# A change to a kernel

A Trainium2 kernel in Tile. Each change is traced through the code before it is run; then its result is given, and at the end why.

## The inputs

From the reference program:

~~~python
D_MODEL = 1024
BATCH = 1
SEQ = 256
DEPTH = 2
GRID_W = 64
CTX_LEN = 256
N_MIXERS = 3
CHUNK = 64
EPS = 1e-6
ALPHA = (2 * DEPTH) ** 0.25
BETA = (8 * DEPTH) ** -0.25
M_INNER = 2 * D_MODEL
M_HEADS = 4
M_DV = M_INNER // M_HEADS
M_DQK = M_DV // 2
M_CONV = 3
A_HEADS = 8
A_QLORA = 384
A_KVLORA = 256
A_DNOPE = 128
A_DROPE = 64
A_DV = 128
ROPE_BASE = 10000.0
Q_BLOCK = 128
G_HEADS = 4
G_DK = D_MODEL // (2 * G_HEADS)
G_DV = D_MODEL // G_HEADS
G_RANK = 16
G_TAU = 16.0
FFN_DIM = 2816
FFN_CONV = 3
kernel_name = "hybrid_mlstm_mla_gla_convffn_trunk"
~~~

The reference program's inputs, by name, type and shape:

~~~text
x: float32 [1, 256, 1024]
c: float32 [1, 1024]
ctx: float32 [1, 256, 1024]
c_ctx: float32 [1024]
ada_w: float32 [2, 1024, 6144]
ada_b: float32 [2, 6144]
ln_g: float32 [2, 2, 1024]
ln_b: float32 [2, 2, 1024]
ffn_w_in: float32 [2, 1024, 5632]
ffn_conv_w: float32 [2, 3, 2816]
ffn_conv_b: float32 [2, 2816]
ffn_w_out: float32 [2, 2816, 1024]
m_w_up: float32 [1, 1024, 2048]
m_conv_w: float32 [1, 3, 2048]
m_conv_b: float32 [1, 2048]
m_w_qk: float32 [1, 2048, 2048]
m_w_v: float32 [1, 2048, 2048]
m_w_gates: float32 [1, 2, 2048, 8]
m_b_gates: float32 [1, 2, 8]
m_w_og: float32 [1, 1024, 2048]
m_norm_g: float32 [1, 2048]
m_w_out: float32 [1, 2048, 1024]
a_w_dq: float32 [1, 1024, 384]
a_q_norm: float32 [1, 384]
a_w_uq: float32 [1, 384, 1536]
a_w_dkv: float32 [1, 1024, 320]
a_kv_norm: float32 [1, 256]
a_w_ukv: float32 [1, 256, 2048]
a_w_out: float32 [1, 1024, 1024]
g_w_qk: float32 [0, 1024, 1024]
g_w_v: float32 [0, 1024, 1024]
g_w_r: float32 [0, 1024, 1024]
g_w_a1: float32 [0, 2, 1024, 16]
g_w_a2: float32 [0, 2, 16, 512]
g_b_a: float32 [0, 2, 512]
g_norm_g: float32 [0, 1024]
g_w_out: float32 [0, 1024, 1024]
~~~

## The kernel

This version passes the check below. Parts that the changes do not touch are left out, as marked.

~~~python
import numpy as np
from contextlib import ExitStack
import concourse.bass as bass
import concourse.tile as tile
from concourse import mybir
F32 = mybir.dt.float32
F32R = mybir.dt.float32r
I32 = mybir.dt.int32
AF = mybir.ActivationFunctionType
ALU = mybir.AluOpType
AX = mybir.AxisListType
D = 1024
SEQ = 256
CTX = 256
T = SEQ + CTX
DEPTH = 2
GRID_W = 64
EPS = 1e-6
ALPHA = float((2 * DEPTH) ** 0.25)
F = 2816
NF = F // 128
H0 = 4
H1 = 8
DN, DR, DV = 128, 64, 128
ROPE_BASE = 10000.0
NEG = -1e30
CW = 1024
NB, NRAW, NU, NS = 3, 3, 31, 15
SUMS = 5
AHEAD = 8
QA, QB, QC = 2, 4, 6
PA, PB, PC = 0, 2, 4
VE = {1: (3, 0), 2: (3, 0), 3: (3, 0)}
ADA_U, ADA_T, ADA_Q, ADA_M, ADA_F = 1.4, 1.3, 1.6, 0.6, 1.25
NUP = 5
GROUPS = ((0, 2), (2, 4), (4, 6), (6, 8))
LOADS = [(c[0], int(c[1])) for c in "a0 r0 r1 x0 r2 a1 r3 r4 x1 a2 x2 x3 a3".split()]
STEPS = [(c[0], int(c[1])) for c in (
    "S0 W0 A0 D3 T0 D6 M0 W1 W2 S1 00 01 W3 W4 A1 03 T1 M1 02 04 10 11 S2 A2 12 T2 M2 13 14 21 "
    "S3 20 A3 24 T3 22 23 M3 31 32 33 34 30").split()]
TAIL = {"mout": 4, "aout": 7, "fout1": 6}
WIDE = {"mout": 5, "aout": 7, "fout1": 10}
YTAIL = 3
def _stat(w, m, kt0, nkt):
    k = w.shape[0] // 128
    a = w.reshape(k, 128, w.shape[1])[kt0:kt0 + nkt, :, m * 128:(m + 1) * 128]
    return a.transpose(1, 0, 2).reshape(128, nkt * 128)
def _mov(w, kt0, nkt):
    k = w.shape[0] // 128
    return w.reshape(k, 128, w.shape[1])[kt0:kt0 + nkt].transpose(1, 0, 2).reshape(128, -1)
def _plan():
    ids, order = {}, []
    def add(key, cols, wide=False):
        if key not in ids:
            ids[key] = (len(ids), cols)
        order.append((key, wide))
    for m in range(16):
        add(("up", m, 0), 1024)
    for s in range(4):
        for c in range(4):
# ... lines 61 to 68 left out
    add(("gates", 0, 0), 256)
    for h in range(H0):
        for j in range(4):
            for c in range(2):
                add(("qk", (h * 2 + j) if j < 2 else (8 + h * 2 + j - 2), c), 1024)
    for g in range(2):
        for k in range(16):
            add(("mout", 0, k), 1024, g == 1 and k >= 16 - WIDE["mout"])
    for p in range(NF):
        add(("fin0", p, 0), 1024)
# ... lines 79 to 83 left out
    for n in ("y21", "y22", "yt4"):
        for j in range(6):
            if (n, j) == ("yt4", 6 - YTAIL):
                for c, m in enumerate((3, 3, 2)):
                    add(("dkv", 0, c), m * 320)
            add((n, 0, j), cols[j], n == "yt4" and j >= 6 - YTAIL)
    for c in range(2):
        add(("ukn", 0, c), 1024, True)
    for c in range(2):
        add(("uv", 0, c), 1024, True)
    for c in range(4):
        add(("dq", 0, c), 768)
    for c, n in enumerate((2, 1)):
        add(("uqr", 0, c), n * 512)
    for c in range(3):
# ... lines 99 to 107 left out
def _pack(i):
    ids, _ = _plan()
    ws = np.zeros((len(ids), 128, CW), np.float32)
    gz = np.concatenate([i["m_w_gates"][0, 0], i["m_w_gates"][0, 1]], axis=1)
    ukv = i["a_w_ukv"][0].reshape(256, H1, DN + DV)
    uq = i["a_w_uq"][0].reshape(384, H1, DN + DR)
    ukn = np.ascontiguousarray(ukv[:, :, :DN]).reshape(256, H1 * DN)
    uv = np.ascontiguousarray(ukv[:, :, DN:]).reshape(256, H1 * DV)
    uqn = np.ascontiguousarray(uq[:, :, :DN]).reshape(384, H1 * DN)
    uqr = np.ascontiguousarray(uq[:, :, DN:]).reshape(384, H1 * DR)
    qn_blocks = np.concatenate([_stat(uqn, h, 0, 3) for h in range(H1)], axis=1)
    kn_blocks = np.concatenate([_stat(ukn, h, 0, 2) for h in range(H1)], axis=1)
    dkv_s = (0, 3, 6)
    for key, (n, cols) in ids.items():
        kind, a, c = key
        if kind == "up":
            b = _stat(i["m_w_up"][0], a, 0, 8)
        elif kind == "og":
            b = _mov(i["m_w_og"][0][:, a * 512:(a + 1) * 512], 2 * c, 2)
        elif kind == "gates":
            b = gz.reshape(16, 128, 16).transpose(1, 0, 2).reshape(128, 256)
        elif kind[0] in "vy":
            x, y = {"11": (0, 0), "t1": (0, 1), "21": (1, 0), "t4": (1, 0)}.get(kind[1:], (1, 1))
            q = (i["m_w_v"] if kind[0] == "v" else i["ffn_w_out"])[0][:, (2 * a + y) * 512:(2 * a + y + 1) * 512]
            b = np.concatenate([q[k * 128:(k + 1) * 128] for k in (4 * c + x, 4 * c + 2 + x)[:cols // 512]], axis=1)
        elif kind == "qk":
            b = _stat(i["m_w_qk"][0], a, 8 * c, 8)
        elif kind == "mout":
            b = _mov(i["m_w_out"][0], c, 1)
        elif kind in ("fin0", "fin1"):
            b = _stat(i["ffn_w_in"][int(kind[-1])], a + NF * c, 0, 8)
        elif kind in ("fout0", "fout1"):
            b = _mov(i["ffn_w_out"][int(kind[-1])], c, 1)
        elif kind == "dkv":
            b = _mov(i["a_w_dkv"][0], dkv_s[c], cols // 320)
        elif kind == "dq":
            b = _mov(i["a_w_dq"][0], 2 * c, 2)
        elif kind == "ukn":
            b = kn_blocks[:, c * 1024:(c + 1) * 1024]
        elif kind == "uv":
            b = _mov(uv, c, 1)
        elif kind == "uqn":
            b = qn_blocks[:, c * 1024:(c + 1) * 1024]
        elif kind == "uqr":
            b = _mov(uqr, 2 * c, cols // 512)
        elif kind == "aout":
            b = _mov(i["a_w_out"][0], c, 1)
        ws[n, :, :cols] = b
    def col(a):
        a = np.asarray(a)
        k = a.shape[-1] // 128
        a = a.reshape(a.shape[:-1] + (k, 128))
        return np.moveaxis(a, -1, 0).reshape(128, -1)
    bg = np.zeros((128, 1), np.float32)
    for z in range(2):
        bg[32 * z:32 * z + 4, 0] = i["m_b_gates"][0, z, :4]
        bg[64 + 32 * z:64 + 32 * z + 4, 0] = i["m_b_gates"][0, z, 4:]
    parts = {
        "cond": np.stack([col(i["c"][0]), col(i["c_ctx"])], -1).reshape(128, 16),
        "ln_g": col(i["ln_g"]), "ln_b": col(i["ln_b"]),
# ... lines 168 to 180 left out
    rows = SEQ // GRID_W
    row = np.repeat(np.arange(rows, dtype=np.float32), GRID_W)
    cl = np.tile(np.arange(GRID_W, dtype=np.float32), rows)
    nf = DR // 4
# ... lines 185 to 189 left out
    rope = np.stack([np.tile(cc, (1, H1)), np.tile(ss, (1, H1))], 0).astype(np.float32)
# ... lines 191 to 202 left out
class Stream:
    def __init__(self, k, ids, order, ws):
        self.k, self.ids, self.order, self.ws = k, ids, order, ws
        self.n = len(order)
# ... lines 207 to 212 left out
        self.bufs = [(0, [("raw", NRAW)] * NRAW)]
# ... lines 214 to 219 left out
    def ring(self, j):
        return [x for x in self.bufs if x[0] <= j][-1]
    def skip(self, n):
        self.nl = self.ns = self.nu = n
    def _room(self):
        if self.nl >= self.n:
            return False
        j0, ring = self.ring(self.nl)
        tag = ring[(self.nl - j0) % len(ring)][0]
        return [self.tags[j] for j in self.raw].count(tag) < [x[0] for x in ring].count(tag)
    def _load(self):
# ... lines 231 to 234 left out
        tag, bufs = ring[(j - j0) % len(ring)]
        t = k.pool.tile([128, CW], F32, tag=tag, name="raw", bufs=bufs)
# ... lines 237 to 239 left out
        elif key[0] not in ("vt2", "yt2"):
# ... lines 241 to 244 left out
    def _sum(self, j):
        key = self.order[j][0]
        if key[0] in ("vt1", "yt1"):
            nc, pin = self.k.nc, self.k.tc.keep_in_program_order
            t2, b11, b22, b12 = [self.raw[i][:, :self.ids[key][1]] for i in range(j - 3, j + 1)]
            pin(nc.vector.tensor_add(b22, b22, b12))
            pin(nc.vector.tensor_add(t2, b22, b11))
            pin(nc.vector.tensor_add(b12, b12, b11))
    def _split(self):
# ... lines 254 to 259 left out
        while self.nsum < min(j + SUMS, self.n):
# ... lines 261 to 263 left out
            self.nsum += 1
        raw = self.raw.pop(j)
        if wide:
            h, l = [k.pool.tile([128, CW], F32R, tag="u", name="wu", bufs=NU) for _ in range(2)]
        else:
            w = k.pool.tile([128, 2, CW], F32R, tag="w", name="w", bufs=NB)
# ... lines 270 to 272 left out
        if key[0] == "gates":
            v = h[:, 0:512].rearrange("p (k x n) -> p k x n", x=2, n=16)
            src = src.rearrange("p (k n) -> p k n", n=16)
            k.nc.scalar.copy(v[:, :, 0], src)
            k.nc.vector.tensor_sub(v[:, :, 1], src, v[:, :, 0])
        else:
            k.nc.scalar.copy(h[:, :cols], src)
            if key[0] in ("vt2", "yt2"):
                k.nc.scalar.dma_start(k.t2d[key[0][0], key[1], key[2]][:, :cols], src)
# ... lines 282 to 286 left out
    def use(self, key, hold=False):
        i = self.nu
        assert self.order[i][0] == key, (self.order[i], key)
        self.live = [j for j in self.live if j >= i or j in self.kept]
        while self.ns < self.n and self.ns < min(i + AHEAD, self.limit) and (self.order[self.ns][1] or len(self.live) < NB):
            self._split()
        self.nu += 1
        if hold:
            self.kept.append(i)
        r = self.hl.pop(i)
        self.last = r[0]
        return r
    def pump(self, limit):
        self.limit = min(limit, self.n)
        while self.ns < self.limit and (self.order[self.ns][1] or len(self.live) < NB):
            self._split()
    def unhold(self, key=None):
        self.kept = [i for i in self.kept if key is not None and self.order[i][0][0] != key]
class K:
    def __init__(self, tc, es, off, a):
        self.tc, self.nc, self.off, self.a = tc, tc.nc, off, a
        self.pool = es.enter_context(tc.tile_pool(name="sb", bufs=1))
        self.psp = es.enter_context(tc.tile_pool(name="ps", bufs=8, space=bass.MemoryType.PSUM))
        self.dr = es.enter_context(tc.tile_pool(name="dr", bufs=1, space=bass.MemoryType.DRAM))
        self.bg, self.bg2, self.acc2, self.late = [], [], 0, []
    def u(self, name="u", dt=F32R):
        return self.pool.tile([128, 2, 512], dt, tag="u", name=name, bufs=NU)
    def uf(self, name="uf"):
        return self.pool.tile([128, 1024], F32, tag="u", name=name, bufs=NU)
    def s2(self, name="s2"):
        return self.pool.tile([128, 512], F32, tag="s2", name=name, bufs=NS)
    def hf(self, name="hf"):
        return self.pool.tile([128, 2, 256], F32R, tag="s2", name=name, bufs=NS)
    def ps(self, name="ps"):
        return self.psp.tile([128, 512], F32, tag="ps", name=name)
    def tiny(self, n, name):
        return self.pool.tile([128, n], F32, tag="tiny%d" % n, name=name, bufs=6 if n < 8 else 4 if n < 16 else 2)
    def mm3(self, out, w, x, start, stop, on=False):
        mm = self.nc.tensor.matmul
        mm(out, w[0], x[0], start=start, stop=False, skip_group_check=on)
        mm(out, w[0], x[1], start=False, stop=False, skip_group_check=on)
        mm(out, w[1], x[0], start=False, stop=stop, skip_group_check=on)
    def split(self, hi, lo, src):
        self.nc.scalar.copy(hi, src)
        self.nc.vector.tensor_sub(lo, src, hi)
    def smc(self, name):
        o, n = self.off[name]
        return self.sm[:, o:o + n]
    def step(self, q):
        if q:
            try:
                next(q[0])
            except StopIteration:
                q.pop(0)
    def tick(self, n=1, n2=0):
        for _ in range(n):
            self.step(self.bg)
        self.acc2 += n2
        while self.acc2 >= 1:
            self.step(self.bg2)
            self.acc2 -= 1
    def take_late(self):
        self.bg, self.late = self.bg + self.late, []
    def drain(self):
        while self.bg:
            self.step(self.bg)
    def setup(self):
        nc, p = self.nc, self.pool
        a = self.a
        self.sm = p.tile([128, a["sm"].shape[1]], F32, name="sm")
# ... lines 357 to 359 left out
        jp = p.tile([128, 128], I32, tag="s2", name="jp", bufs=NS)
        nc.gpsimd.iota(jp, pattern=[[1, 128]], base=0, channel_multiplier=-1)
        self.ident = p.tile([128, 128], F32, name="ident")
        nc.vector.tensor_scalar(self.ident, jp, 0.0, None, op0=ALU.is_equal)
        self.mask = p.tile([128, 2, 128], F32, name="mask")
        nc.vector.tensor_scalar(self.mask[:, 0], jp, 0.0, NEG, op0=ALU.is_gt, op1=ALU.mult)
        nc.vector.tensor_scalar(self.mask[:, 1], jp, 0.0, NEG, op0=ALU.is_lt, op1=ALU.mult)
        self.k1 = p.tile([128, 1], F32, name="k1")
        nc.vector.memset(self.k1, 1.0)
        self.zero = p.tile([128, 512], F32R, tag="s2", name="zero", bufs=NS)
        nc.vector.memset(self.zero.bitcast(F32), 0.0)
        self.keps = p.tile([128, 1], F32, name="keps")
        nc.vector.memset(self.keps, EPS)
        self.cond = p.tile([128, 8, 2], F32, name="cond")
        nc.scalar.activation(self.cond.rearrange("p a b -> p (a b)"), self.smc("cond"), AF.Silu)
        self.condr = p.tile([128, 8, 4], F32R, name="condr")
        self.split(self.condr[:, :, 0:2], self.condr[:, :, 2:4], self.cond)
        self.mod0 = p.tile([128, 2, 8, 2], F32, name="mod0")
        self.modc = {(0, c): self.mod0[:, c] for c in range(2)}
        self.gd = {}
        self.adav = p.tile([128, 32], F32, name="adav")
        nc.vector.memset(self.adav, 0.0)
        for l in range(2):
            for c in (3, 4) if l == 0 else (0, 1, 3, 4):
                self.modc[l, c] = p.tile([128, 8, 2], F32, name="mod%d%d" % (l, c))
            for c in (2, 5):
                self.gd[l, c] = self.dr.tile([2, D], F32, name="gd%d%d" % (l, c))
    def ada_split(self, g):
        r = []
        ws = self.adaw.pop(g)
        for w in ws:
            hi, lo = [self.pool.tile([128, 1024], F32R, tag="u", name="adas", bufs=NU) for _ in range(2)]
            n = 512 if g == 0 and w is ws[-1] else 1024
            for i in range(0, 1024, n):
                self.split(hi[:, i:i + n], lo[:, i:i + n], w[:, i:i + n])
            r.append((hi, lo))
        return r
    def ada_rows(self, g, parts):
        nc = self.nc
        f0, f1 = GROUPS[g]
        nf = f1 - f0
        n = 256 * nf
        pr = self.ps("adar")
        for i, (hi, lo) in enumerate(parts):
            for kk in range(1024 // n):
                k = i * (1024 // n) + kk
                c = slice(kk * n, (kk + 1) * n)
                for x in (hi, lo):
                    nc.tensor.matmul(pr[0:4, :n], self.condr[:, k, :], x[:, c], start=k == 0 and x is hi,
                                     stop=k == 7 and x is lo)
        r = self.s2("adarow")
        nc.scalar.copy(r[0:4, :n], pr[0:4, :n])
        return r
    def ada_T(self, g, r):
        nf = GROUPS[g][1] - GROUPS[g][0]
        pt = self.ps("adat")
        for i in range(2 * nf):
            self.nc.tensor.transpose(pt[:, 4 * i:4 * i + 4], r[0:4, i * 128:(i + 1) * 128], self.ident[0:4, 0:4])
        return pt
    def ada_cols(self, g, pt):
        nc = self.nc
        f0, f1 = GROUPS[g]
        nf = f1 - f0
        t = self.tiny(8, "adt")[:, 0:4 * nf].rearrange("p (c f b) -> p c f b", c=2, b=2)
        p = pt[:, 0:8 * nf].rearrange("p (c f b) -> p c f b", c=2, b=4)
        b = self.smc("ada_b").rearrange("p (c f) -> p c f", c=2)[:, :, f0:f1].unsqueeze(3).to_broadcast([128, 2, nf, 2])
        nc.vector.tensor_tensor(t, p[:, :, :, 2:4], b, op=ALU.add)
        nc.vector.tensor_tensor(self.mod0[:, :, f0:f1, :], p[:, :, :, 0:2], t, op=ALU.add)
    def ada_bg(self, l, c, k0, k1, nconds):
        nc = self.nc
        if c in (2, 5):
            v = self.adav
            col = v[:, 0:8 * nconds].rearrange("p (j k) -> p k j", k=8)
        else:
            col = self.modc[l, c][:, :, 0:nconds]
        for k in range(k0, k1):
            w = self.art.pop(0)
            self.ar_load()
            for j in range(nconds):
                o = self.pool.tile([128, 1024], F32, tag="junk", name="junk", bufs=1)
                self.gate(col[0:1, k, j:j + 1])
                nc.vector.scalar_tensor_tensor(o, w, 1.0, self.bc[j], op0=ALU.mult, op1=ALU.mult,
                                               accum_out=col[:, k, j:j + 1])
                yield
        b = self.smc("ada_c")[:, 48 * l + 8 * c + k0:48 * l + 8 * c + k1].unsqueeze(2).to_broadcast([128, k1 - k0, nconds])
        col = col[:, k0:k1]
        nc.vector.scalar_tensor_tensor(col, col, 1.0 if c in (1, 4) else 0.0, b, op0=ALU.add, op1=ALU.add)
        if c in (2, 5):
            t = self.pool.tile([128, 32], F32, tag="adat", name="adat", bufs=1)
            nc.vector.transpose(t, v)
            for q in range(4):
                nc.sync.dma_start(self.gd[l, c].rearrange("j (k q i) -> q (j k) i", q=4, i=32)[q, 0:8 * nconds],
                                  t[32 * q:32 * q + 8 * nconds])
    def gate(self, ap):
        self.nc.scalar.copy(ap, self.st.last[0:1, 0:1].bitcast(F32))
    def ar_load(self):
        if self.arq:
            l, c, k = self.arq.pop(0)
            w = self.pool.tile([128, 1024], F32, tag=("ar", "ar", "ar1")[self.nar % 3], name="ar", bufs=(2, 2, 1)[self.nar % 3])
            self.nar += 1
            self.nc.sync.dma_start(w, self.a["adaT"][l, c, k])
            self.art.append(w)
    def ada_all(self, items):
        nc = self.nc
        self.bc = []
        for j in range(2):
            r = self.pool.tile([128, 1024], F32, tag="acc", name="bc", bufs=2)
# ... lines 467 to 469 left out
        self.arq = [(l, c, k) for l, c, k0, k1 in items for k in range(k0, k1)]
        self.art, self.nar = [], 0
        for _ in range(2):
            self.ar_load()
        for _ in range(2):
            yield
        for r in self.bc:
            nc.scalar.activation(r, r, AF.Silu)
        yield
        for l, c, k0, k1 in items:
            yield from self.ada_bg(l, c, k0, k1, 2 if l == 0 or c < 2 else 1)
        self.bc = None
    def mod_tiles(self, ks):
        nc = self.nc
        sh, sc = self.modc[0, 0], self.modc[0, 1]
        for k in ks:
            x = self.xT[k]
            for g in range(2):
                c = 1 - g
                v = x[:, g * 256:(g + 1) * 256]
                if g == 0:
                    nc.vector.tensor_scalar(v, v, sc[:, k, c:c + 1], sh[:, k, c:c + 1], op0=ALU.mult, op1=ALU.add)
                else:
                    nc.scalar.activation(v, v, AF.Identity, bias=sh[:, k, c:c + 1], scale=sc[:, k, c:c + 1])
            if k == 0:
                self.h_split(k)
        for k in ks:
            if k > 0:
                self.h_split(k)
    def h_split(self, k):
        h = self.u("hT")
        self.split(h[:, 0, :], h[:, 1, :], self.xT[k])
        self.hT.append(h)
    def start_up(self):
        nc, st = self.nc, self.st
        self.hT = []
        self.xcd = self.dr.tile([16, 128, 512], F32, name="xcd")
        self.xmd = self.dr.tile([16, 128, 512], F32, name="xmd")
        self.t2d = {(n, p, j): self.dr.tile([128, 1024], F32, name="t2d")
                    for n, a, b in (("v", 2, 4), ("y", 1, 6)) for p in range(a) for j in range(b)}
        self.xA, self.x1, self.xc, self.xcr = {}, {}, [], []
        w, ps, raws = [], [], []
        src = self.a["ada_w"][0]
        self.adaw, self.xT = {}, []
        for op, g in LOADS:
            f0, f1 = GROUPS[g] if op != "r" else (0, 0)
            if op == "a":
                wd = 128 * (f1 - f0)
                nk = 512 // wd
                self.adaw[g] = []
                for k in range(8):
                    if k % nk == 0:
                        t = self.uf("adaw")
                        self.adaw[g].append(t)
                    ap = bass.AP(tensor=src.tensor, offset=src.offset + k * 128 * 6 * D + f0 * 128,
                                 ap=[[6 * D, 128], [D, 2], [1, wd]])
                    c = k % nk * 2 * wd
                    nc.sync.dma_start(t[:, c:c + 2 * wd].rearrange("p (a b) -> p a b", a=2), ap)
            elif op == "x":
                for i in range(f0, f1):
                    x = self.s2("xT")
                    nc.sync.dma_start(x, self.a["tokT"][i])
                    self.xT.append(x)
            else:
                n, _ = st.ids["up", g, 0]
                r = self.pool.tile([128, 1024], F32, tag="raw" if g < 3 else "ar", name="raw0",
                                   bufs=NRAW if g < 3 else 2)
                nc.sync.dma_start(r, st.ws[n])
                raws.append(r)
        def wsplit(m):
            if m < 3:
                t = self.pool.tile([128, 2, CW], F32R, tag="w", name="w", bufs=NB)
                h, l = t[:, 0], t[:, 1]
            elif m == 3:
                h, l = [self.pool.tile([128, CW], F32R, tag="acc", name="w0", bufs=2) for _ in range(2)]
            else:
                h, l = [self.pool.tile([128, CW], F32R, tag="u", name="w0", bufs=NU) for _ in range(2)]
            self.split(h, l, raws[m])
            w.append((h, l))
            ps.append(self.ps("up"))
        def part(g, ms):
            for m in ms:
                for k in range(*GROUPS[g]):
                    c = slice(k * 128, (k + 1) * 128)
                    self.mm3(ps[m], (w[m][0][:, c], w[m][1][:, c]), (self.hT[k][:, 0], self.hT[k][:, 1]),
                             k == 0, k == 7)
        e = mybir.EngineType
        idle = self.ps("idle")
        rows = {}
        with self.tc.manual_schedule(engines={e.PE, e.DVE, e.Activation}):
            for op, g in STEPS:
                if op == "S":
                    rows[g] = self.ada_split(g)
                elif op == "A":
                    rows[g] = self.ada_rows(g, rows[g])
                elif op == "T":
                    rows[g] = self.ada_T(g, rows[g])
                elif op == "M":
                    self.ada_cols(g, rows.pop(g))
                    self.mod_tiles(range(*GROUPS[g]))
                elif op == "W":
                    wsplit(g)
                elif op == "D":
                    for _ in range(g):
                        nc.tensor.matmul(idle, self.zero[:, 0:128], self.zero, start=True, stop=True)
                else:
                    part(int(op), [g])
        for m in range(NUP):
            self.up_evac(m, ps[m])
    def conv(self, ps, w3, b, tmp, n):
        nc = self.nc
        nseg = n // 256
        nc.scalar.activation(tmp[:, :n], ps[:, :n], AF.Identity, bias=b, scale=w3[1])
        t3 = tmp[:, :n].rearrange("p (s t) -> p s t", s=nseg)
        p3 = ps[:, :n].rearrange("p (s t) -> p s t", s=nseg)
        nc.vector.scalar_tensor_tensor(t3[:, :, 1:256], p3[:, :, 0:255], w3[0], t3[:, :, 1:256],
                                       op0=ALU.mult, op1=ALU.add)
        nc.vector.scalar_tensor_tensor(t3[:, :, 0:255], p3[:, :, 1:256], w3[2], t3[:, :, 0:255],
                                       op0=ALU.mult, op1=ALU.add)
        nc.scalar.activation(tmp[:, :n], tmp[:, :n], AF.Silu)
    def up_evac(self, m, ps):
        mcw, mcb = self.smc("mcw"), self.smc("mcb")
        raw = self.s2("xr")
        self.nc.scalar.copy(raw, ps)
        j = m // 2
        if m % 2:
            xm = self.u("xm")
            self.split(xm[:, 0], xm[:, 1], ps)
            self.xA[2, j], self.xA[3, j] = xm[:, :, 0:256], xm[:, :, 256:512]
        else:
            self.x1[j] = xm = self.u("x1")
            self.split(xm[:, 0, 0:256], xm[:, 1, 0:256], ps[:, 0:256])
            self.xA[1, j] = xm[:, :, 0:256]
        self.nc.gpsimd.dma_start(self.xmd[m], raw)
        tmp = self.s2("cv")
        self.conv(ps, [mcw[:, j * 16 + m:j * 16 + m + 1] for j in range(3)], mcb[:, m:m + 1], tmp, 512)
        self.nc.gpsimd.dma_start(self.xcd[m], tmp)
    def w_up(self):
        st = self.st
        for m in range(NUP, 16):
            w = st.use(("up", m, 0))
            ps = self.ps("up")
            for k in range(8):
                c = slice(k * 128, (k + 1) * 128)
                self.mm3(ps, (w[0][:, c], w[1][:, c]), (self.hT[k][:, 0], self.hT[k][:, 1]), k == 0, k == 7)
            self.up_evac(m, ps)
            self.tick(0, ADA_U)
    def xc_load(self, k):
        pin = self.tc.keep_in_program_order
        if k < 16:
            x = self.s2("xcr")
            pin(self.nc.scalar.dma_start(x, self.xcd[k]))
            self.xcr.append(x)
        if len(self.xcr) > 3 or k >= 16:
            x = self.xcr.pop(0)
            u = self.u("xc")
            pin(self.nc.scalar.copy(u[:, 0], x))
            self.nc.vector.tensor_sub(u[:, 1], x, u[:, 0])
            self.xc.append(u)
    def tokmm(self, key, s, x, evac, each=None):
# ... lines 630 to 632 left out
        for c in range(nk // 2):
            w = st.use((key, s, c))
            for kk in range(2):
                k = 2 * c + kk
                for t in range(4):
                    ts = slice(t * 128, (t + 1) * 128)
                    cs = slice(kk * 512, (kk + 1) * 512)
                    self.mm3(pss[t], (x[k][:, 0, ts], x[k][:, 1, ts]), (w[0][:, cs], w[1][:, cs]),
                             k == 0, k == nk - 1)
            self.tick(1, ADA_T)
            if each is not None:
                each(s, c)
        for t in range(4):
            evac(s, t, pss[t])
    def w_og(self):
        self.od = self.dr.tile([H0, 4, 128, 512], F32, name="od")
        def evac(s, t, ps):
            o = self.s2("o")
            self.nc.scalar.activation(o, ps, AF.Sigmoid)
            self.nc.scalar.dma_start(self.od[s, t], o)
        for s in range(4):
            self.tokmm("og", s, self.hT, evac)
        self.hT = None
    def x_sums(self):
# ... lines 657 to 659 left out
        def load(j):
            r[j] = [self.s2("xs1"), self.s2("xs2")]
            for i in range(2):
                nc.gpsimd.dma_start(r[j][i], self.xmd[2 * j + i])
# ... lines 664 to 666 left out
        for j in range(8):
            x1, x2 = r.pop(j)
            nc.vector.tensor_sub(x2[:, b], x1[:, b], x2[:, b])
            nc.vector.tensor_sub(x1[:, b], x1[:, a], x1[:, b])
            nc.vector.tensor_sub(x1[:, a], x2[:, b], x1[:, a])
            nc.vector.tensor_add(x2[:, a], x2[:, a], x1[:, a])
            yield
            if j < 6:
                load(j + 2)
            u = self.u("s23")
            self.split(u[:, 0], u[:, 1], x1)
            self.xA["S2", j], self.xA["S3", j] = u[:, :, a], u[:, :, b]
            u = self.x1.pop(j)
            self.split(u[:, 0, b], u[:, 1, b], x2[:, b])
            self.xA["S1", j] = u[:, :, b]
            if j % 2 == 0:
                u4 = self.u("s4")
            c = (a, b)[j % 2]
            self.split(u4[:, 0, c], u4[:, 1, c], x2[:, a])
            self.xA["S4", j] = u4[:, :, c]
            yield
    def w_v(self):
        nc, st, A = self.nc, self.st, self.xA
        self.vd = self.dr.tile([H0, 4, 128, 512], F32, name="vd")
        def prod(ps, a, w, h, j, on=False):
            for b in range(2):
                ts = slice(b * 128, (b + 1) * 128)
                cs = slice(h * 512, (h + 1) * 512)
                self.mm3(ps[b], (a[:, 0, ts], a[:, 1, ts]), (w[0][:, cs], w[1][:, cs]), j == 0 and not on, j == 7, on)
        def pair(name):
            return [self.ps(name) for _ in range(2)]
        def put(s, t, v):
            nc.gpsimd.dma_start(self.vd[s, t], v)
        for p in range(2):
            p6, p1, p7, p5 = [pair("tok") for _ in range(4)]
            for i in range(4):
                for name, ps, x in (("vt2", p6, "S2"), ("v11", p1, 1), ("vt3", p7, "S3"), ("vt1", p5, "S1")):
                    w = st.use((name, p, i))
                    for h in range(2):
# ... lines 706 to 738 left out
    def gates(self):
        gp = self.ps("gates")
        w = self.st.use(("gates", 0, 0))[0]
        for k in range(16):
            for x in range(2):
                self.nc.tensor.matmul(gp[0:32], w[:, k * 32:(k + 1) * 32], self.xc[k][:, x],
                                      start=k == 0 and x == 0, stop=k == 15 and x == 1)
        return gp
    def gate_chain(self, gp):
# ... lines 748 to 750 left out
        R = slice(0, 64)
        sel = self.pool.tile([32, 128], F32R, tag="s2", name="sel", bufs=NS)
# ... lines 753 to 775 left out
        def scan(o, x, op):
            nc.vector.tensor_tensor_scan(o[0:32], on[0:32], x[0:32], 0.0, op0=ALU.mult, op1=op)
            yield
            nc.vector.tensor_tensor_scan(o[32:64, 0:256][:, ::-1], on[32:64, 0:256], x[32:64, 0:256][:, ::-1],
                                         0.0, op0=ALU.mult, op1=op)
            nc.vector.tensor_tensor_scan(o[32:64, 256:512][:, ::-1], on[32:64, 0:256], x[32:64, 256:512][:, ::-1],
                                         o[32:64, 0:1], op0=ALU.mult, op1=op)
            yield
# ... lines 784 to 789 left out
        self.ad = self.dr.tile([2, 4, 512], F32, name="ad")
# ... lines 791 to 793 left out
        for _ in range(5):
# ... lines 795 to 800 left out
        self.gcol = self.pool.tile([128, 2, 4, 64], F32, tag="s2", name="gcol", bufs=NS)
# ... lines 802 to 820 left out
    def s_mm(self, h):
        nc = self.nc
        q = [self.qk.pop((h, 0)), self.qk.pop((h, 1))]
        kk = [self.qk.pop((h, 2)), self.qk.pop((h, 3))]
        pc = self.ps("sc")
# ... lines 826 to 837 left out
        S = []
# ... lines 839 to 843 left out
    def head(self, h, S, big=False):
# ... lines 845 to 855 left out
        P = []
        for g in range(3):
            jbs = [0, 1] if g == 0 else [g + 1]
            if big:
                w = self.uf("W")
                W = [w[:, 0:512], w[:, 512:1024]]
            else:
                W = [self.s2("W0"), self.s2("W1")]
# ... lines 864 to 893 left out
            R = self.tiny(4, "R")
# ... lines 895 to 979 left out
        nc.scalar.activation(ss, ss, AF.Sqrt, bias=self.keps, scale=1.0 / 512.0)
# ... lines 981 to 996 left out
    def bcast(self, row, name):
        ts = []
        for h in range(2):
            t = self.s2(name)
            self.nc.gpsimd.dma_start(t, row[:, h * 512:(h + 1) * 512].to_broadcast([128, 512]))
            ts.append(t)
        return ts
# ... lines 1004 to 1047 left out
    def ln_mod_cols(self, ln, l, c, cond):
        nc = self.nc
        A = self.tiny(8, "lnA")
        B = self.tiny(8, "lnB")
        g = self.smc("ln_g")[:, ln * 8:(ln + 1) * 8]
        b = self.smc("ln_b")[:, ln * 8:(ln + 1) * 8]
        sc = self.modc[l, c + 1][:, :, cond]
        sh = self.modc[l, c][:, :, cond]
        nc.vector.tensor_tensor(A, g, sc, op=ALU.mult)
        nc.vector.tensor_tensor(B, b, sc, op=ALU.mult)
        nc.vector.tensor_tensor(B, B, sh, op=ALU.add)
        return A, B
# ... lines 1060 to 1083 left out
    def ln_x(self, ln, zs, dst):
        nc = self.nc
        g = self.bcast(self.a["ln_g"][ln:ln + 1, :], "gr")
        b = self.bcast(self.a["ln_b"][ln:ln + 1, :], "br")
        yield
        for t in range(2):
            for h in range(2):
                c = slice(h * 512, (h + 1) * 512)
                nc.vector.tensor_tensor(zs[t][:, c], zs[t][:, c], g[h], op=ALU.mult)
                nc.vector.tensor_tensor(zs[t][:, c], zs[t][:, c], b[h], op=ALU.add)
                nc.gpsimd.dma_start(dst[t][:, c], zs[t][:, c])
                yield
    def outmm(self, key, ks, act, pss, toks, nk, nt, last=False, n2=0):
        def mms(k, w, t, ps, cs):
            hi, lo = act(k)
            ts = slice(toks + t * 128, toks + (t + 1) * 128)
            self.mm3(ps, (hi[:, ts], lo[:, ts]), (w[0][:, cs], w[1][:, cs]), k == 0, k == nk - 1)
        ks = list(ks)
# ... lines 1102 to 1116 left out
    def acc4(self, fine=False):
        r = []
        for t in range(2):
            cuts = (0, 512, 768, 1024) if fine and t else (0, 512, 1024)
            r.append([(self.ps("y")[:, 0:b - a], slice(a, b)) for a, b in zip(cuts, cuts[1:])])
        return r
    def res_load(self, src, t0):
        xs = []
        for t in range(2):
            hs = []
            for h in range(2):
                x = self.s2("xres")
                self.nc.gpsimd.dma_start(x, src[t0 + t][:, h * 512:(h + 1) * 512])
                hs.append(x)
            xs.append(hs)
        return xs
    def ffn_half(self, ps, w, hT, g):
        gs = slice(g * 256, (g + 1) * 256)
        for k in range(8):
            c = slice(k * 128, (k + 1) * 128)
            hi, lo = hT(k)
            self.mm3(ps[:, gs], (w[0][:, c], w[1][:, c]), (hi[:, gs], lo[:, gs]), k == 0, k == 7)
    def ffn_pre(self, l, hT):
        r = []
        for n in range(NB):
            w = self.st.use(("fin%d" % l, n // 2, n % 2), hold=True)
            ps = self.ps("fin")
            self.ffn_half(ps, w, hT, 0)
            r.append((w, ps))
        return r
# ... lines 1147 to 1194 left out
    def act_sums(self, j, x1, x2):
# ... lines 1196 to 1199 left out
        d = self.dr.tile([128, 768], F32, name="fd")
# ... lines 1201 to 1214 left out
        nc, st, A = self.nc, self.st, self.fa
        pin = self.tc.keep_in_program_order
        parts = [("2", i) for i in range(6)] + [("S4", i) for i in range(6)] + [("3", i) for i in range(6)]
# ... lines 1218 to 1235 left out
        def prod(ps, x, w, i, bs=(0, 1), on=False):
            for h in range(2 if i < 5 else 1):
                j = 2 * i + h
                a = A[x, j]
                for b in bs:
                    ts = slice(b * 128, (b + 1) * 128)
                    cs = slice(h * 512, (h + 1) * 512)
                    self.mm3(ps[b], (a[:, 0, ts], a[:, 1, ts]), (w[0][:, cs], w[1][:, cs]), j == 0 and not on, j == 10, on)
        def pair():
            return [self.ps("y") for _ in range(2)]
        lo, hi = slice(0, 512), slice(512, 1024)
# ... lines 1247 to 1290 left out
        def add(g, c, ps, bs=(0, 1)):
            for b in bs:
                t = self.s2("zp")
                zz = z[2 * g + b][:, c]
                nc.vector.tensor_tensor(t, ps[b], gate[g][:, c], op=ALU.mult)
                nc.vector.scalar_tensor_tensor(zz, zz, ALPHA, t, op0=ALU.mult, op1=ALU.add)
                nc.vector.bn_stats(stats[2 * g + b][:, c.start // 512], zz)
        def last():
            for b in range(2):
                add(1, hi, vv, (b,))
                yield
# ... lines 1302 to 1323 left out
        ws = [(i, st.use(("yt4", 0, i), hold=True)) for i in range(6 - YTAIL, 6)]
# ... lines 1325 to 1343 left out
    def rms(self, ps, n, dst):
        nc = self.nc
        ss = self.tiny(1, "rs")
        nc.scalar.activation(dst, ps, AF.Square, accum_out=ss)
        nc.scalar.activation(ss, ss, AF.Sqrt, bias=self.keps, scale=1.0 / n)
        nc.vector.reciprocal(ss, ss)
        nc.vector.tensor_scalar(dst, ps, ss, None, op0=ALU.mult)
    def rope_rows(self, out, src, t, n):
        nc = self.nc
        r = self.s2("rp")
        cc, ss = self.ropet[t]
        v = lambda ap: ap.rearrange("p (g two f) -> p g two f", two=2, f=16)
        nc.vector.tensor_tensor(v(r[:, :n]), v(src)[:, :, ::-1, :], v(ss[:, :n]), op=ALU.mult)
        nc.vector.tensor_tensor(out, src, cc[:, :n], op=ALU.mult)
        nc.vector.tensor_tensor(out, out, r[:, :n], op=ALU.add)
    def dkv_mm(self, hT, wd):
        rows = [self.ps("dkv"), self.ps("dkv")]
        for k in range(8):
            w = wd[k // 3]
            c = slice((k % 3) * 320, (k % 3 + 1) * 320)
            hi, lo = hT(k)
            self.tick(k % 2)
            for t in range(2):
                ts = slice(t * 128, (t + 1) * 128)
                self.mm3(rows[t][:, :320], (hi[:, ts], lo[:, ts]), (w[0][:, c], w[1][:, c]), k == 0, k == 7)
        return rows
    def dkv_rows(self, rows, t0):
        nc = self.nc
        out = []
# ... lines 1373 to 1415 left out
    def uv(self, ts):
        for t in ts:
            ts = slice(t * 128, (t + 1) * 128)
            for h in range(2):
                ps = self.ps("v1")
                c = slice(h * 512, (h + 1) * 512)
                for k in range(2):
                    self.mm3(ps, (self.ckT[k][:, 0, ts], self.ckT[k][:, 1, ts]),
                             (self.wv[k][0][:, c], self.wv[k][1][:, c]), k == 0, k == 1)
                u = self.u("v1")
                self.split(u[:, 0], u[:, 1], ps)
                self.v1.append(u)
    def mla_ctx(self, hc):
        self.wd = [self.st.use(("dkv", 0, c), hold=True) for c in range(3)]
        self.ckT = [self.u("ckT0"), self.u("ckT1")]
        self.krT = self.u("krT")
        self.nc.vector.memset(self.krT[64:128, 1].bitcast(F32), 0.0)
        self.dkv_T(self.dkv_rows(self.dkv_mm(hc, self.wd), 0), 0)
    def rope_load(self):
        self.ropet = []
        for t in range(2):
            r = self.pool.tile([128, 2, 512], F32, tag="ar", name="rope", bufs=2)
            self.nc.sync.dma_start(r, self.a["rope"][:, t * 128:(t + 1) * 128, :].rearrange("a p f -> p a f"))
            self.ropet.append((r[:, 0], r[:, 1]))
    def mla_kv(self):
        st = self.st
        self.wk = [st.use(("ukn", 0, c)) for c in range(2)]
        self.wv = [st.use(("uv", 0, c)) for c in range(2)]
        self.kn = [self.u("kn") for _ in range(H1)]
        self.v1 = []
    def mla(self, hl):
        nc, st = self.nc, self.st
        st.limit = [x[0] for x in st.order].index(("aout", 0, 0))
        rows = self.dkv_rows(self.dkv_mm(hl, self.wd), 2)
# ... lines 1450 to 1496 left out
        scale = float((DN + DR) ** -0.5)
        qr = []
        for t in range(2):
            r = self.s2("qr")
            self.rope_rows(r, pss[t], t, 512)
            u = self.pool.tile([128, H1, 2, 64], F32R, tag="u", name="qrs", bufs=NU)
# ... lines 1503 to 1524 left out
        def rotary(i):
            pt = self.ps("qrT")
            for j in range(2):
                for t in range(2):
                    nc.tensor.transpose(pt[:, j * 256 + t * 128:j * 256 + (t + 1) * 128],
                                        qr[t][:, 2 * i + j].rearrange("p a b -> p (a b)").bitcast(F32), self.ident)
            u = self.pool.tile([128, 512], F32R, tag="s2", name="qrT", bufs=NS)
            nc.scalar.copy(u, pt)
            qrT.append(u)
        krT = self.krT
        def scores(h):
            Ps = []
            for t in range(2):
# ... lines 1538 to 1544 left out
                P = self.s2("P1")
# ... lines 1546 to 1551 left out
        def trans(h, Ps):
            PT = []
# ... lines 1554 to 1564 left out
        def attend(h, PT):
            ps = self.ps("o1")
            for s in range(4):
                vu = v[s * 2 + h // 4]
                vc = slice((h % 4) * 128, (h % 4 + 1) * 128)
                pc = slice((s % 2) * 256, (s % 2 + 1) * 256)
                self.mm3(ps[:, 0:256], (vu[:, 0, vc], vu[:, 1, vc]), (PT[s // 2][:, 0, pc], PT[s // 2][:, 1, pc]),
                         s == 0, s == 3)
            if h % 2 == 0:
                oT.append(self.u("oT"))
            oc = slice((h % 2) * 256, (h % 2 + 1) * 256)
            self.split(oT[-1][:, 0, oc], oT[-1][:, 1, oc], ps[:, 0:256])
# ... lines 1577 to 1599 left out
def build(tc, off, a, out):
    es = ExitStack()
    with es:
# ... lines 1603 to 1619 left out
        S = None
        tt = None
        k.hn = {}
        for h in range(H0):
# ... lines 1624 to 1635 left out
            S = k.s_mm(h)
# ... lines 1637 to 1653 left out
        x1d = k.dr.tile([4, 128, D], F32, name="x1d")
        gb = {}
        h0 = [k.u("h0") for _ in range(8)]
        def after0(pss, xr, gate, g, ln, l, c, dst, xdst):
            cond = 1 - g
            A, B = k.ln_mod_cols(ln, l, c, cond)
            yield from k.ln_rows(pss, xr, gate)
            zs = k.zs
            yield from k.ln_T(zs, A, B, dst, g == 1)
            if xdst is not None:
                k.late.append(k.ln_x(ln, zs, xdst))
# ... lines 1665 to 1688 left out
        x2d = k.dr.tile([2, 128, D], F32, name="x2d")
        def half(us):
            return lambda i: tuple(us[i // 2][:, n, (i % 2) * 256:(i % 2 + 1) * 256] for n in range(2))
        hc, hl = half(hcu), half(hlu)
        def mid(g, zs, stats, first=None):
            if g is None:
                st.limit = kv0 + PA
                k.rope_load()
                k.mla_ctx(hc)
                return
            return norm1(g, zs, stats, first)
        def norm1(g, zs, stats, first):
            A, B = k.ln_mod_cols(1, 1, 0, 1 - g)
            if first is not None:
                first()
                hlu.extend([k.u("hl") for _ in range(4)])
            yield from k.z_norm(zs, stats)
            yield from k.ln_T(zs, A, B, hl if g else hc, g == 1)
            if g:
                k.late.append(k.ln_x(1, zs, [x2d[0], x2d[1]]))
# ... lines 1709 to 1737 left out
        x3d = k.dr.tile([2, 128, D], F32, name="x3d")
# ... lines 1739 to 1760 left out
def kernel(**inputs):
# ... lines 1762 to 1767 left out
    for n, v in arrays.items():
        feeds["in_" + n] = v
        aps[n] = nc.dram_tensor("in_" + n, v.shape, mybir.dt.from_np(v.dtype), kind="ExternalInput").ap()
    out = nc.dram_tensor("out_0_dram", (SEQ, D), F32, kind="ExternalOutput").ap()
# ... lines 1772 to 1776 left out
~~~

## The check

Each version is built for the chip and then run in the instruction-level simulator with its race detector on. The run must end, and the outputs must be finite and agree with the reference within bounds. A version can fail by a data race, a semaphore race, a deadlock, NaN or inf, wrong values, a read of memory that it has not written, or a refusal by the build. The simulator fills memory that was never written with NaN and refuses most reads of bytes that still belong to an earlier tile. Tile gives a tile its slot at its first write; tiles of one tag take their slots in the order in which the code first writes them, while other ready work may be reordered; a deadlock over slots is found when the kernel is built. The race detector takes semaphore waits and drains, with what follows from them, as order. Queue order serves between TensorE's matmuls and transposes, except in the row-tile case below; on another engine it does not order a compute instruction's write after an earlier compute instruction's read, whatever the distance. It also counts as data races, when nothing orders them, two engines on one PSUM bank and 32-partition quadrant, reads included; two matmuls from different row tiles of one tiling mode into one bank and quadrant; and two Pool instructions in which different Q7 cores both read or both write the same 16 partitions, the cores being counted from each operand's start partition. A wait on an engine's compute instruction covers its earlier compute instructions. Most reads of SBUF or PSUM bytes last written under another tensor's name are refused, padding included.

## Change 1, to the kernel above

~~~diff
--- before.py
+++ after.py
@@ -34,10 +34,12 @@
 ADA_U, ADA_T, ADA_Q, ADA_M, ADA_F = 1.4, 1.3, 1.6, 0.6, 1.25
 NUP = 5
 GROUPS = ((0, 2), (2, 4), (4, 6), (6, 8))
-LOADS = [(c[0], int(c[1])) for c in "a0 r0 r1 x0 r2 a1 r3 r4 x1 a2 x2 x3 a3".split()]
-STEPS = [(c[0], int(c[1])) for c in (
-    "S0 W0 A0 D3 T0 D6 M0 W1 W2 S1 00 01 W3 W4 A1 03 T1 M1 02 04 10 11 S2 A2 12 T2 M2 13 14 21 "
-    "S3 20 A3 24 T3 22 23 M3 31 32 33 34 30").split()]
+LOADS = [(c[0], int(c[1])) for c in "a0 a1 x0 r0 r1 r2 x1 r3 a2 r4 x2 a3 x3".split()]
+STEPS = (
+    "S00 A00 S01 S02 S03 S10 A01 A02 A03 S11 C0 D4 T0 O0 S12 A10 A11 A12 S13 E0 E1 A13 D3 W00 H0 V00 H1 C1 W10 T1 O1 "
+    "V10 W20 E2 E3 H2 V01 H3 V11 V02 W30 W01 S20 W11 S21 V12 V20 V30 S22 V21 V22 V13 S23 V31 V32 W21 A20 A21 A22 W40 "
+    "A23 V23 C2 T2 V14 O2 S30 E4 W31 E5 H4 V03 V33 H5 V04 A30 V24 V40 S31 V50 S32 V51 A31 V41 A32 S33 V42 A33 V52 "
+    "W41 V53 C3 T3 O3 V43 E6 V44 V54 V34 H6 V60 V61 V62 E7 H7 V70 V71 V72 V63 V73 V74 V64").split()
 TAIL = {"mout": 4, "aout": 7, "fout1": 6}
 WIDE = {"mout": 5, "aout": 7, "fout1": 10}
 YTAIL = 3
@@ -384,31 +386,19 @@
                 self.modc[l, c] = p.tile([128, 8, 2], F32, name="mod%d%d" % (l, c))
             for c in (2, 5):
                 self.gd[l, c] = self.dr.tile([2, D], F32, name="gd%d%d" % (l, c))
-    def ada_split(self, g):
-        r = []
-        ws = self.adaw.pop(g)
-        for w in ws:
-            hi, lo = [self.pool.tile([128, 1024], F32R, tag="u", name="adas", bufs=NU) for _ in range(2)]
-            n = 512 if g == 0 and w is ws[-1] else 1024
-            for i in range(0, 1024, n):
-                self.split(hi[:, i:i + n], lo[:, i:i + n], w[:, i:i + n])
-            r.append((hi, lo))
-        return r
-    def ada_rows(self, g, parts):
-        nc = self.nc
-        f0, f1 = GROUPS[g]
-        nf = f1 - f0
-        n = 256 * nf
-        pr = self.ps("adar")
-        for i, (hi, lo) in enumerate(parts):
-            for kk in range(1024 // n):
-                k = i * (1024 // n) + kk
-                c = slice(kk * n, (kk + 1) * n)
-                for x in (hi, lo):
-                    nc.tensor.matmul(pr[0:4, :n], self.condr[:, k, :], x[:, c], start=k == 0 and x is hi,
-                                     stop=k == 7 and x is lo)
+    def ada_split(self, w):
+        hi, lo = [self.pool.tile([128, 1024], F32R, tag="u", name="adas", bufs=NU) for _ in range(2)]
+        self.split(hi, lo, w)
+        return hi, lo
+    def ada_mm(self, pr, i, parts):
+        for x in parts:
+            for kk in range(2):
+                k = 2 * i + kk
+                self.nc.tensor.matmul(pr[0:4], self.condr[:, k, :], x[:, kk * 512:(kk + 1) * 512],
+                                      start=k == 0 and x is parts[0], stop=k == 7 and x is parts[1])
+    def ada_copy(self, pr):
         r = self.s2("adarow")
-        nc.scalar.copy(r[0:4, :n], pr[0:4, :n])
+        self.nc.scalar.copy(r[0:4], pr[0:4])
         return r
     def ada_T(self, g, r):
         nf = GROUPS[g][1] - GROUPS[g][0]
@@ -479,23 +469,17 @@
         for l, c, k0, k1 in items:
             yield from self.ada_bg(l, c, k0, k1, 2 if l == 0 or c < 2 else 1)
         self.bc = None
-    def mod_tiles(self, ks):
+    def mod_tile(self, k):
         nc = self.nc
         sh, sc = self.modc[0, 0], self.modc[0, 1]
-        for k in ks:
-            x = self.xT[k]
-            for g in range(2):
-                c = 1 - g
-                v = x[:, g * 256:(g + 1) * 256]
-                if g == 0:
-                    nc.vector.tensor_scalar(v, v, sc[:, k, c:c + 1], sh[:, k, c:c + 1], op0=ALU.mult, op1=ALU.add)
-                else:
-                    nc.scalar.activation(v, v, AF.Identity, bias=sh[:, k, c:c + 1], scale=sc[:, k, c:c + 1])
-            if k == 0:
-                self.h_split(k)
-        for k in ks:
-            if k > 0:
-                self.h_split(k)
+        x = self.xT[k]
+        for g in range(2):
+            c = 1 - g
+            v = x[:, g * 256:(g + 1) * 256]
+            if g == 0:
+                nc.vector.tensor_scalar(v, v, sc[:, k, c:c + 1], sh[:, k, c:c + 1], op0=ALU.mult, op1=ALU.add)
+            else:
+                nc.scalar.activation(v, v, AF.Identity, bias=sh[:, k, c:c + 1], scale=sc[:, k, c:c + 1])
     def h_split(self, k):
         h = self.u("hT")
         self.split(h[:, 0, :], h[:, 1, :], self.xT[k])
@@ -536,44 +520,53 @@
                                    bufs=NRAW if g < 3 else 2)
                 nc.sync.dma_start(r, st.ws[n])
                 raws.append(r)
-        def wsplit(m):
-            if m < 3:
-                t = self.pool.tile([128, 2, CW], F32R, tag="w", name="w", bufs=NB)
-                h, l = t[:, 0], t[:, 1]
-            elif m == 3:
-                h, l = [self.pool.tile([128, CW], F32R, tag="acc", name="w0", bufs=2) for _ in range(2)]
-            else:
-                h, l = [self.pool.tile([128, CW], F32R, tag="u", name="w0", bufs=NU) for _ in range(2)]
-            self.split(h, l, raws[m])
-            w.append((h, l))
-            ps.append(self.ps("up"))
-        def part(g, ms):
-            for m in ms:
-                for k in range(*GROUPS[g]):
+        def wsplit(m, i):
+            if i == 0:
+                if m < 3:
+                    t = self.pool.tile([128, 2, CW], F32R, tag="w", name="w", bufs=NB)
+                    h, l = t[:, 0], t[:, 1]
+                elif m == 3:
+                    h, l = [self.pool.tile([128, CW], F32R, tag="acc", name="w0", bufs=2) for _ in range(2)]
+                else:
+                    h, l = [self.pool.tile([128, CW], F32R, tag="u", name="w0", bufs=NU) for _ in range(2)]
+                w.append((h, l))
+                ps.append(self.ps("up"))
+            c = slice(i * 512, (i + 1) * 512)
+            self.split(w[m][0][:, c], w[m][1][:, c], raws[m][:, c])
+        e = mybir.EngineType
+        idle = self.ps("idle")
+        rows, parts, made = {}, {}, [0] * NUP
+        with self.tc.manual_schedule(engines={e.PE, e.DVE, e.Activation}):
+            for step in STEPS:
+                op, n = step[0], [int(x) for x in step[1:]]
+                g = n[0]
+                if op == "S":
+                    parts[g, n[1]] = self.ada_split(self.adaw[g][n[1]])
+                elif op == "A":
+                    if n[1] == 0:
+                        rows[g] = self.ps("adar")
+                    self.ada_mm(rows[g], n[1], parts.pop((g, n[1])))
+                elif op == "C":
+                    rows[g] = self.ada_copy(rows[g])
+                elif op == "T":
+                    rows[g] = self.ada_T(g, rows[g])
+                elif op == "O":
+                    self.ada_cols(g, rows.pop(g))
+                elif op == "E":
+                    self.mod_tile(g)
+                elif op == "H":
+                    self.h_split(g)
+                elif op == "W":
+                    wsplit(g, n[1])
+                elif op == "V":
+                    k, m = n
                     c = slice(k * 128, (k + 1) * 128)
                     self.mm3(ps[m], (w[m][0][:, c], w[m][1][:, c]), (self.hT[k][:, 0], self.hT[k][:, 1]),
-                             k == 0, k == 7)
-        e = mybir.EngineType
-        idle = self.ps("idle")
-        rows = {}
-        with self.tc.manual_schedule(engines={e.PE, e.DVE, e.Activation}):
-            for op, g in STEPS:
-                if op == "S":
-                    rows[g] = self.ada_split(g)
-                elif op == "A":
-                    rows[g] = self.ada_rows(g, rows[g])
-                elif op == "T":
-                    rows[g] = self.ada_T(g, rows[g])
-                elif op == "M":
-                    self.ada_cols(g, rows.pop(g))
-                    self.mod_tiles(range(*GROUPS[g]))
-                elif op == "W":
-                    wsplit(g)
-                elif op == "D":
+                             made[m] == 0, made[m] == 7)
+                    made[m] += 1
+                else:
                     for _ in range(g):
                         nc.tensor.matmul(idle, self.zero[:, 0:128], self.zero, start=True, stop=True)
-                else:
-                    part(int(op), [g])
         for m in range(NUP):
             self.up_evac(m, ps[m])
     def conv(self, ps, w3, b, tmp, n):
~~~

### Trace

1. The diff in order.
 - `LOADS`: the same 13 tokens reordered; tags "u" (adaw), "raw"/"ar" (r0 to r4), "s2" (xT), all on the sync queue.
 - `STEPS`: now strings of an op and one or two digits.
 - `ada_split(w)`: one adaw tile per call, two "u" tiles written. `ada_mm`: eight 512-column products become four per call into `pr[0:4]`. `ada_copy`: PSUM to an "s2" row tile.
 - `mod_tile(k)`: one xT tile, with `h_split` called separately.
 - `wsplit(m, i)`: half of a weight tile per call.
 - The schedule loop: the ops S A C T O E H W V D, with `made[m]` giving start and stop.

2. `LOADS`. Does any list come out in another order? `raws.append` meets r0, r1, r2, r3, r4 in that order, and `xT.append` meets x0, x1, x2, x3, so `raws[m]` and `xT[k]` keep their meaning. Each `adaw[g]` has wd = 256 and nk = 2, so 8 k give 4 tiles. Tile i holds k = 2i in columns 0:512 and k = 2i+1 in 512:1024, all 1024 columns written. There are 16 adaw tiles against NU = 31, 3 raw against 3, 2 "ar" against 2 and 8 xT in 15 s2 slots, so no load waits behind a later one.

3. `ada_mm` indices. i = 0: k = 0 and 1 for hi, then for lo; start is true only for k = 0 with `parts[0]`, the first product. i = 1: k = 2, 3, no flags. i = 3: k = 6, 7; stop falls on k = 7 with lo, the last product issued. The A tokens of each group run 0, 1, 2, 3 (A00 A01 A02 A03; A10 to A13; A20 to A23; A30 to A33), and each S comes before its A: S13 then A13, S23 then A23, S33 then A33. The weights are `condr[:, k, :]`, [128,4] F32R, against [128,512] F32R, output [4,512], one bank. Does the hi/lo reorder matter? It only changes the order of the fp32 sum. Closed.

4. Row chain. C0 follows A03, T0 follows C0, O0 follows T0. C1 follows A13, then W10, T1, O1. C2 follows A23, then T2, V14, O2. C3 comes after A33, then T3 and O3. `ada_copy` writes `r[0:4]` over 512 columns; `ada_T` reads `r[0:4, i*128:(i+1)*128]` for i = 0..3, all written under that tile. `ada_cols` is unchanged: 2·nf = 4 transposes fill `pt[:, 0:16]`, and it reads `pt[:, 0:16]`. ScalarE reading PSUM and writing SBUF is legal by the PSUM table.

5. Modulation. E0 and E1 come after O0, which wrote mod0 columns 0:2; E2 E3 follow O1, E4 E5 follow O2, E6 and E7 follow O3. Every H k comes after its E k: H0 after E0, H3 after E3, H4 after E5, H7 right after E7. H runs 0 to 7 in ascending order, so `self.hT.append` leaves `hT[k]` at index k. The removed `mod_tiles` did the same work per tile.

6. V steps: are all 40 there, and each after its operands? By m:
 - m 0: k = 0,1,2,3,4,5,6,7.
 - m 1: k = 0,1,2,3,5,4,6,7.
 - m 2: k = 0,1,2,3,4,5,6,7.
 - m 3: k = 1,2,0,3,5,4,6,7.
 - m 4: k = 1,0,2,4,5,3,7,6.
 Eight distinct each. `made[m]` runs 0 to 7, so start is on the first issued (k = 1 for m 3 and 4) and stop on the eighth. In `mm3` start sits on the first product only. Each `ps[m]` is a [128,512] fp32 tile, one whole 2 KiB bank. The Trainium skill's PSUM page says `first_mm` clears bits over the bank and the quadrants written; with one group per bank, interleaved groups do not clear one another.

7. Weight halves. W m 0 covers columns 0:512 (k 0..3), W m 1 covers 512:1024 (k 4..7). First uses: V00 after W00, V01 after W10, V02 after W20, V13 after W30, V14 after W40. Upper halves: V40 after W01, V51 after W11, V42 after W21, V53 after W31, V44 after W41. None reads an unwritten half. `w.append` and `ps.append` happen at i = 0 in the order m = 0..4, so indices agree. `raws[m]` is read by both halves, and its release waits for the second, since a release depends on all accessors.

8. PSUM slots, 8. First writes in order: adar0, idle (D4), adat0, adar1, up0, adat1, up1, up2, up3, adar2, adat2, up4, adar3, adat3. Does one find all eight live? adar0 ends at C0, adat0 at O0, idle at D3, adar1 at C1, adat1 at O1. At up3: up0, up1, up2 and itself, 4 live. At up4: up0 to up3, adat2, up4, 6. At T3: five up tiles and adat3, with adar3 until the copy, 7. A slot is always freed by work earlier in the code, so no cycle forms. Strict rotation is not required: the earlier step list would then also have put adat2 on up0's live bank, so slots come from a free pool.

9. "u" slots, 31. Sixteen adaw first. At S03: 12 adaw unsplit plus the one being split, and adas of S01, S02, S03 (6): 19. At S13: 9 adaw plus adas 2, about 11. At S23: 5 adaw, 8 adas, 4 hT: 17. At the end: 8 hT and the 2 tiles of w0 for m = 4. `self.adaw` is no longer popped; does the Python reference hold the slot? The release is generated per tile from its accessors, and nothing printed ties it to a reference. `self.xT` likewise keeps its eight s2 tiles without being cleared in a printed line.

10. "s2", 15. xT 8, zero, jp, and at most one adarow at a time since C, T pairs are adjacent. The lines left out of `setup` could hold further s2 tiles, but the demand is not above the old one. "acc" holds w0 for m 3 until V73; `ada_all` takes it only after `start_up`.

11. Engine cycle under `manual_schedule`: PE, DVE and Activation each follow program order, and steps 3 to 7 found every producer earlier in that one order; the SP loads wait on nothing later. So the three orders cannot close a loop.

12. Parsing: `int(x) for x in step[1:]` on "D4" gives [4]; the `else` branch receives only D. `k, m = n` occurs only with two digits. `n`, `k`, `c` shadow nothing used afterwards; `e` is set before its use. `x is parts[0]` compares the same tile objects.

13. Weighing. No step left a fault. The riskiest new access is a V product over a half-written weight tile; the order W41 … V43 … V44 and its counterparts in step 7 close it, and `made[m] == 0` closes the out-of-order k. What remains is builder behaviour over slots in left-out lines. Expected: the version passes.

Verdict before the run: it passes the check (chance of passing: 90 in 100).

### Result

The version passed the check. It also gave the right result on a Trainium2 chip.

## Why change 1 passed

A near version read memory that it had not written, or went out of bounds:

~~~text
RuntimeError: Attempt to read data for psum tensor up_332 (id: 9) accessed memory that's potentially conflicting with
  - adar_194 (line 323, 
~~~

From that version to this one:

~~~diff
--- before.py
+++ after.py
@@ -536,5 +536,5 @@
         e = mybir.EngineType
         idle = self.ps("idle")
-        rows, parts = {}, {}
+        rows, parts, made = {}, {}, [0] * NUP
         with self.tc.manual_schedule(engines={e.PE, e.DVE, e.Activation}):
             for step in STEPS:
@@ -563,5 +563,6 @@
                     c = slice(k * 128, (k + 1) * 128)
                     self.mm3(ps[m], (w[m][0][:, c], w[m][1][:, c]), (self.hT[k][:, 0], self.hT[k][:, 1]),
-                             k == 0, k == 7)
+                             made[m] == 0, made[m] == 7)
+                    made[m] += 1
                 else:
                     for _ in range(g):
~~~

The place that could break is the new `STEPS` order. Channel tile m = 3 is fed as V13, V23, V03, V33, V53, V43, V63, V73, and m = 4 as V14, V04, V24, V44, V54, V34, V74, V64. The first product into `ps[3]` and `ps[4]` therefore has k = 1, not 0, and the last into `ps[4]` has k = 6.

The rule, from the Trainium skill's PSUM page, is that a matmul without `first_mm` adds to whatever is there where the bit is set; so here, in banks that earlier tiles may have used, the first matmul of each `ps[m]` group must clear the written bits. `made[m] == 0, made[m] == 7` ties start and stop to issue order.

The near version wrote `k == 0, k == 7`. V13 then entered its bank without a start, which is an accumulating read. The message fits: a read for `up_332` met bytes of `adar_194`, an earlier row tile that had used the bank. It names no m; m = 3 is likely, because V13 precedes V14.

By the same page, V03's start would later discard k = 1 and 2, and V04's would discard k = 1, giving wrong sums on a chip (not run). The passing version also gave the right result on a chip.

The trace in hindsight. Step 6 decided it: it listed all five k orders and put start "on the first issued (k = 1 for m 3 and 4)". The recount agrees, 40 products in all.

Step 1 is false in "eight 512-column products become four per call": the old `ada_rows` issued 16 for a group (8 k times hi and lo), and the new code spreads the same 16 over four calls.

Step 10 is false in "C, T pairs are adjacent": D4 lies between C0 and T0, and W10 between C1 and T1. Still only one adarow is alive at a time.

Steps 8 and 9 rested partly on a guess at slot release, and step 10 on left-out lines of `setup`. The build and the run settle those for this version.

To carry over. When a change reorders the products of an accumulation group, list the issue order per PSUM tile and check that start and stop fall on the first and last product issued, not on a fixed k.
